# A change to a kernel

A Trainium2 kernel in raw Bass. Each change is traced through the code before it is run; then its result is given, and at the end why.

## The inputs

From the reference program:

~~~python
D_MODEL = 1024
BATCH = 1
SEQ = 1024
DEPTH = 2
DEC_BATCH = 8
DEC_SEQ = 4
PAST_LEN = 8192
PAGE_SIZE = 128
N_MIXERS = 2
BRANCH = D_MODEL
HEAD_DIM = 128
N_HEADS = BRANCH // HEAD_DIM
HEAD_DK = HEAD_DIM
HEAD_DV = HEAD_DIM
CONV_W = 3
HGRN_CHUNK = 64
N_CONV_LAYERS = (DEPTH + 1) // 2
N_HGRN_LAYERS = DEPTH // 2
RMS_EPS = 1e-6
LOG_F_FLOOR = -20.0
kernel_name = "hybrid_shortconv_hgrn2_decode_step"
_drawn_inputs = setup_inputs
def setup_inputs(seed: int = 0) -> dict:
    key = jax.random.key(seed)
    ks = jax.random.split(key, 11)
    E = BRANCH
    return {
        "x_prompt": jax.random.normal(ks[0], (BATCH, SEQ, D_MODEL), jnp.float32),
        "x_sample": jax.random.normal(ks[1], (DEC_BATCH, DEC_SEQ, D_MODEL), jnp.float32),
        "state_conv": jax.random.normal(ks[2], (N_CONV_LAYERS, DEC_BATCH, CONV_W - 1, E), jnp.float32),
        "state_hgrn": 0.5 * jax.random.normal(ks[3], (N_HGRN_LAYERS, DEC_BATCH, N_HEADS, HEAD_DK, HEAD_DV), jnp.float32),
        "norm_pre": 1.0 + 0.05 * jax.random.normal(ks[4], (DEPTH, D_MODEL), jnp.float32),
        "w_in": jax.random.normal(ks[5], (DEPTH, D_MODEL, 4 * E), jnp.float32) * D_MODEL ** -0.5,
        "conv_w": jax.random.normal(ks[6], (N_CONV_LAYERS, CONV_W, E), jnp.float32) * CONV_W ** -0.5,
        "hgrn_lb_logits": 0.5 * jax.random.normal(ks[7], (N_HGRN_LAYERS, E), jnp.float32),
        "hgrn_onorm": 1.0 + 0.05 * jax.random.normal(ks[8], (N_HGRN_LAYERS, HEAD_DV), jnp.float32),
        "w_out": jax.random.normal(ks[9], (DEPTH, E, D_MODEL), jnp.float32) * E ** -0.5,
        "norm_post": 1.0 + 0.05 * jax.random.normal(ks[10], (DEPTH, D_MODEL), jnp.float32),
    }
def setup_inputs(seed=0):
    import zlib
    import numpy as np
    out = dict(_drawn_inputs(seed))
    spreads = {}
    factors = {}
    for name, (base, spread) in spreads.items():
        noise = np.random.default_rng([zlib.crc32(name.encode()), seed]).standard_normal(out[name].shape)
        drawn = base * np.exp(spread * noise) if base else spread * noise
        out[name] = __import__('jax').numpy.asarray(drawn.astype(out[name].dtype))
    for name, factor in factors.items():
        out[name] = (out[name] * factor).astype(out[name].dtype)
    return out
~~~

## The kernel

This version passes the check below. Parts that the changes do not touch are left out, as marked.

~~~python
from contextlib import ExitStack
import concourse.bass as bass
from concourse import mybir
F32 = mybir.dt.float32
F32R = mybir.dt.float32r
U8 = mybir.dt.uint8
ALU = mybir.AluOpType
ACT = mybir.ActivationFunctionType
AX = mybir.AxisListType
P = 128
HP = P // 2
D = 1024
KT = D // P
NP = 1024
NB, NS = 8, 4
NSAMP = NB * NS
T = NP + NSAMP
CH = T // 3
NCH = 3
CK = NP // P
# ... lines 21 to 32 left out
HT, QT = T // 2, T // 4
NQ = 4
KH = KT // 2
# ... lines 36 to 39 left out
class Events:
    def __init__(self, sem, names):
        self.sem, self.names = sem, list(names)
        self.index = {n: k for k, n in enumerate(self.names)}
        self.cursor = 0
    def now(self, name):
        assert self.names[self.cursor % len(self.names)] == name, (name, self.names[self.cursor % len(self.names)])
        self.cursor += 1
        return self.sem
    def many(self, *names):
        for n in names:
            self.now(n)
        return self.sem, len(names)
    def at(self, round_, name):
        return round_ * len(self.names) + self.index[name] + 1
def build(nc, x_prompt, x_sample, state_conv, state_hgrn, norm_pre, w_in, conv_w, lb_logits, onorm,
          w_out, norm_post, y_prompt, y_sample, conv_p, conv_s, hgrn_p, hgrn_s):
    ctx = ExitStack()
    with ctx:
        def sb(name, shape, dt=F32):
            return ctx.enter_context(nc.sbuf_tensor(name, shape, dt))
        def sem(name):
            return ctx.enter_context(nc.semaphore(name))
# ... lines 63 to 69 left out
        arena = sb("arena", [P, ARENA])
# ... lines 71 to 79 left out
        B_OP = {"m1": operand(reg_a, 0), "m2": operand(reg_a, 1), "m6": operand(reg_a, 2), "m7": operand(reg_a, 3),
# ... lines 81 to 88 left out
        ident = sb("ident", [P, P])
        cst = sb("cst", [P, 65])
        PRE, POST, CW, LBL, ONRM = 0, 2 * KT, 4 * KT, 7 * KT, 8 * KT
# ... lines 92 to 117 left out
        UL = 2 + NP
# ... lines 119 to 145 left out
        r_Q, r_f, r_q, r_kr, r_vr, r_g = [pl.take(T) for _ in range(6)]
        r_vt = pl.take((CK + 1) * P)
# ... lines 148 to 188 left out
        def o_part(i, half):
            rows = (wraw[:, 0].rearrange("p k c -> p (k c)"), wraw[:, 1].rearrange("p k c -> p (k c)"), r_q, r_vr)[i]
            return rows[:, half * HALF:(half + 1) * HALF]
        bank = [ctx.enter_context(nc.psum_tensor(f"bank{i}", [P, 512], F32)) for i in range(8)]
# ... lines 193 to 200 left out
        pool_ev = Events(sem("pool_ev"), ["id0", "id"] + [f"m{m}{s}" for m in MASKED for s in "abc"]
                         + [f"b{g}{s}" for g in range(3) for s in "abc"]
                         + ["d0", "d1", "d2", "e0", "e1", "e2", "qb0", "as0"])
        S_AN = Events(sem("start_act_norm"), ["sq", "sd"])
        S_AT = Events(sem("start_act_split"), ["hi"])
        S_DN = Events(sem("start_dve_norm"), ["rs", "xn"])
        S_DT = Events(sem("start_dve_split"), ["ta", "tb"])
        S_LO = Events(sem("start_dve_lo"), ["lo"])
        T_DVE = Events(sem("sums_dve"), ["t1", "t3", "t2", "l7", "l6", "l5", "t4", "l4"])
        T_ACT = Events(sem("sums_act"), ["h5", "h7", "h6", "h4"])
        S_PE = Events(sem("start_pe"), ["ta", "tb"])
        eps_set = sem("eps_set")
        K_PE, K_DVE, K_ACT = sem("const_pe"), sem("const_dve"), sem("const_act")
        F_ACT = Events(sem("first_act"), [f"g{q}" for q in range(NQ)])
        F_DVE = Events(sem("first_dve"), ["st", "cw", "a0", "a1", "a2", "last", "o"])
        W_HI = Events(sem("block_hi"), PRODUCTS)
        W_LO = Events(sem("block_lo"), ["s3", "s1", "m1", "m2", "s2", "s4", "m6", "m7", "m5", "m4", "m3"])
        M_PE = Events(sem("block_product"), [f"{m}{q}" for m in PRODUCTS for q in range(2)])
        C_ACT = Events(sem("conv_act"), [f"{s}{side}{q}" for side in "ab" for s in ("m1", "u2", "m7") for q in range(2)]
                       + ["g1", "g0"])
        PAIR = [f"c{x}{{}}{q}" for x in ("11", "22", "21") for q in range(2)]
        C_DVE = Events(sem("conv_dve"), [n.format("a") for n in PAIR] + ["u0", "u10", "u11", "st", "cw", "a0", "a1", "a2", "last"]
                       + [n.format("b") for n in PAIR[0:2]] + ["acc0"] + [n.format("b") for n in PAIR[2:]])
        O_DVE = Events(sem("conv_out_dve"), ["acc10", "acc11", "oz", "o"])
        oc_hi, oc_lo = sem("conv_o_hi"), sem("conv_o_lo")
        tail_pe, tail_act = sem("state_pe"), sem("state_act")
        y_done, w_used, part_done, part_moved = sem("y_done"), sem("w_out_used"), sem("part_done"), sem("part_moved")
        A_PO = Events(sem("out_act"), ["s0", "s1", "sd1", "sq", "sd2"])
        V_PO = Events(sem("out_dve"), ["t0", "ms", "t1", "rs", "x1", "rs2", "xn"])
        P_TR = Events(sem("turn_pe"), ["ta", "tb"])
        V_TR = Events(sem("turn_dve"), ["ga", "gb", "lo"])
        A_TR = Events(sem("turn_act"), ["hi"])
        A_P2 = Events(sem("out2_act"), ["s0", "s1", "sd1"])
        V_P2 = Events(sem("out2_dve"), ["t0", "ms", "t1", "rs", "x"])
        first_half_x = sem("first_half_x")
        Q_PE = [Events(sem("sample_pe"), ["y", "n1", "n2", "tr"]), Events(sem("sample2_pe"), ["y", "n1"])]
        Q_ACT = [Events(sem("sample_act"), ["sq", "sd", "sq2", "sd2", "hi"]), Events(sem("sample2_act"), ["sq", "sd"])]
        Q_DVE = [Events(sem("sample_dve"), ["t", "rs", "x", "rs2", "xn", "g", "lo"]),
                 Events(sem("sample2_dve"), ["t", "rs", "x"])]
        same_set, smp_in = sem("same_row_set"), sem("sample_o_kept")
        smp_x_in, smp_g_in = [[sem(f"{n}{i}_in") for i in range(2)] for n in ("sample_x", "sample_g")]
        smp_kept, smp_out = sem("sample_x1_stored"), sem("sample_y_stored")
        out1_in = [sem(f"w_out1_in{k}") for k in range(2, KT)]
# ... lines 244 to 250 stand in the diff
                                     "sn0", "snew", "w64", "c64", "u64"]
                    + [f"s{c}" for c in range(CK)] + ["r0", "r1", "rs", "on0", "on1", "ons"])
        AR = Events(sem("rec_act"), ["gc", "vh", "vt", "kts", "os", "sqs", "kt", "sq0", "sq1", "sd"])
        pool_rec, pool_one, am_zero = sem("rec_pool"), sem("gate_ones"), sem("am_zero")
        E_ACT = Events(sem("last_head_act"), ["fa", "k", "qc"])
        ot_done, o_rdy, o_hi, o_lo = sem("ot_done"), sem("o_rdy"), sem("o_hi"), sem("o_lo")
        s0_in, s0_out, sp_out = sem("s0_in"), sem("s0_out"), sem("sp_out")
        g_in = sem("norm_post_in")
        xr_in = [sem(f"residual_in{i}") for i in range(3)]
        stored = [sem(f"rows_stored{i}") for i in range(3)]
        cout = sem("conv_out")
        NW1 = 4
        NW2, NW3 = NW1 + KT, NW1 + 5 * KT
        LOADED = 2 * (KT - 1)
        LOADED2 = LOADED - (KT - 2) // 2
        SLOT_W = (NW1 // 2 + 1 + LOADED) * 16
        G_IN2 = 4 * NQ
        G_OUT2 = G_IN2 + 4 * KT * NCH
        LASTP = 2 * (KT - 1) - 1
        J0_BANK = (0, 1, 2, 7)
        X_BANKS = ((6, 7), (0, 1))
        Y_BANKS, Z_BANKS = (2, 3), (4, 5)
        def wsrc(w, col):
            return w[:, bass.ds(col, P)].rearrange("(k p) c -> p k c", p=P)
        def emptied(n):
            return n + 1
        def bank_use(n):
            return n - KT
        MID = 6.5
        OUT_RAW = (wraw[:, 0], wraw[:, 1], *[r[:, 0:D].rearrange("p (k c) -> p k c", k=KT) for r in (r_q, r_vr, r_f)],
                   wraw[:, 0], wraw[:, 1], r_q[:, 0:D].rearrange("p (k c) -> p k c", k=KT))
        SLOT0, SLOT1 = (NW3 // 2 + 1 + LOADED2) * 16, ((NW3 + 1) // 2 + 1 + LOADED2) * 16
        OUT_LANDED = ((w_in_s[0], SLOT0), (w_in_s[1], SLOT1), (out_in_q, 16), (out_in_v, 16), (out_in_f, 16),
# ... lines 284 to 294 left out
        def _(sp):
# ... lines 296 to 366 left out
            for i in range(CK):
                if i == 0:
# ... lines 369 to 374 left out
                    for q in range(4):
                        cols, own = quarter(q)
                        sp.dma_start(x1_dram[NP:T, cols], smp_x[0][own, :]).then_inc(smp_kept, 16)
# ... lines 378 to 395 left out
            sp.wait_ge(PR.sem, PR.at(KT - 1, "vt"))
            load_out(3)
            sp.wait_ge(VR.sem, VR.at(KT - 1, "i1"))
            sp.wait_ge(AR.sem, AR.at(KT - 1, "gc"))
# ... lines 400 to 405 left out
            for q in range(4):
                cols, own = quarter(q)
                sp.dma_start(smp_x[1][own, :], x1_dram[NP:T, cols]).then_inc(smp_x_in[1], 16)
# ... lines 409 to 451 left out
        def _(pool):
            pool.memset(ident[:, :], 0.0).then_inc(pool_ev.now("id0"), 1)
            pool.wait_ge(pool_ev.sem, pool_ev.at(0, "id0"))
            pool.affine_select(out=ident[:, :], in_=ident[:, :], compare_op=ALU.not_equal, fill=1.0, base=0,
# ... lines 456 to 504 left out
        def _(pe):
            pe.wait_ge(pool_ev.sem, pool_ev.at(0, "id"))
            pe.wait_ge(vec_in, 5 * 16)
            nc.tensor.transpose(bank[7][:, 0:65], st_vec[0:65, :], ident[0:65, 0:65]).then_inc(K_PE, 1)
            pe.wait_ge(cst_in, 16)
            for k in range(KT):
                mm = nc.tensor.transpose(bank[6][:, k * 16:(k + 1) * 16], st_row[0:16, k * P:(k + 1) * P],
                                         ident[0:16, 0:16])
# ... lines 513 to 517 left out
            def turn_input(i):
# ... lines 519 to 522 left out
                for half in range(2):
                    for k in range(4):
                        kk = half * 4 + k
                        mm = nc.tensor.transpose(bank[pairs[i % 2][half]][:, k * P:k * P + r],
                                                 st_n[i % 2][0:r, kk * P:(kk + 1) * P], ident[0:r, 0:r])
# ... lines 528 to 554 left out
            def keep_busy(n):
                for k in range(n):
                    nc.tensor.transpose(bank[0][:, 0:P], ident[:, :], ident[:, :])
# ... lines 558 to 624 left out
            pe.wait_ge(C_DVE.sem, C_DVE.at(KT - 2, "last"))
            pe.wait_ge(C_DVE.sem, C_DVE.at(KT - 2, "u11"))
            for half in range(2):
                for k in range(4):
                    kk = half * 4 + k
                    mm = nc.tensor.transpose(bank[6 + half][0:18, k * P:(k + 1) * P],
                                             c_last[:, kk * 18:(kk + 1) * 18], ident[:, :])
# ... lines 632 to 654 left out
            def turn_rows(i):
# ... lines 656 to 661 left out
                for half, name in enumerate(("ta", "tb")):
                    for k in range(4):
                        kk = half * 4 + k
                        mm = nc.tensor.transpose(bank[6 + half][:, k * P:k * P + r],
                                                 o_n[i % 2][0:r, kk * P:(kk + 1) * P], ident[0:r, 0:r])
# ... lines 667 to 699 left out
            for cc in range(2):
                mm = nc.tensor.transpose(bank[7][:, (1 + cc) * P:(2 + cc) * P], smp_n[:, cc * P:(cc + 1) * P], ident[:, :])
# ... lines 702 to 709 left out
                        mm.then_inc(y_done, 1)
                    elif i == CK - 1 and k < 2:
                        mm.then_inc(w_used, 1)
                    if (i, k) in TURN:
                        turn_rows(TURN[i, k])
            h1, o1 = planes(reg_a), planes(reg_b)
            def tokens(c, n=P):
                return slice(c * P, c * P + n)
            def level(h, m):
                b = bank[3 + LEVELS.index(m) % 2]
                if m >= 32:
                    for i in range(NP // (2 * m)):
                        at, first = 2 * i * m, (i % 2 * m if m == HP else 0)
                        mm = nc.tensor.matmul(b[first:first + m, i * m:(i + 1) * m], r_K[:, at:at + m], r_Q[:, at + m:at + 2 * m],
                                              start=True, stop=True)
                else:
                    for i in range(2 * CK):
                        at, rows = i * HP, slice(i % 2 * HP, (i % 2 + 1) * HP)
                        rhs = r_Q[:, at:at + HP].rearrange("p (b two r) -> p b two r", two=2, r=m)[:, :, 1, :]
                        mm = nc.tensor.matmul(b[rows, i * HP // 2:(i + 1) * HP // 2].rearrange("p (b r) -> p b r", r=m),
                                              r_K[:, at:at + HP], rhs, start=True, stop=True)
                mm.then_inc(PR.now(f"L{m}"), 1)
            def turn_output(h):
                pe.wait_ge(VR.sem, VR.at(h, "ons"))
                for c in range(CK):
                    nc.tensor.transpose(bank[5 + c // 4][:, tokens(c % 4)], r_kt[:, tokens(c)], ident[:, :])
                nc.tensor.transpose(bank[7][:, 256:256 + P], r_kt[:, CK * P:], ident[:, :]).then_inc(ot_done, 1)
            def rec(h, s, last):
                if s == 0:
                    if last is not None:
                        turn_output(last)
                elif s == 1:
                    for c in range(NCH):
                        pe.wait_ge(bank_free[c], emptied(bank_use(NW2) + 2 + 4 * h))
# ... lines 744 to 751 stand in the diff
                    for i in range(2 * CK):
                        at, rows = i * HP, slice(i % 2 * HP, (i % 2 + 1) * HP)
                        nc.tensor.matmul(bank[3 + i // CK][rows, i % CK * HP:(i % CK + 1) * HP], r_K[:, at:at + HP],
# ... lines 755 to 760 stand in the diff
                    level(h, 8)
                elif s == 6:
                    pe.wait_ge(VR.sem, VR.at(h, "w8"))
                    level(h, 16)
                    pe.wait_ge(AR.sem, AR.at(h, "kts"))
                    pe.wait_ge(VR.sem, VR.at(h, "kl"))
                    pe.wait_ge(s0_in, h * 16 + 16)
                    for odd in range(2):
                        for g in range(NG):
                            b = 2 * g + odd
                            at = b * GR + (0 if odd else NS)
                            mm = nc.tensor.matmul(bank[7][group_rows(g), 0:P], r_qb[:, at:at + GR], r_s[:, tokens(b)],
                                                  start=not odd, stop=False)
                    for g in range(NG):
                        mm = nc.tensor.matmul(bank[7][group_rows(g), 0:P], r_as[:, g * GR:(g + 1) * GR],
                                              r_vt[:, CK * P:], start=False, stop=True)
                    mm.then_inc(PR.now("os"), 1)
                    pe.wait_ge(AR.sem, AR.at(h, "vt"))
                    for half in range(2):
                        mm = nc.tensor.matmul(bank[5 + half][:, :], kv_stk[0:STK, CK * P:],
                                              kv_stk[0:STK, half * 512:(half + 1) * 512], start=True, stop=True)
                    mm.then_inc(PR.now("us"), 1)
                elif s == MID:
                    pe.wait_ge(VR.sem, VR.at(h, "w16"))
# ... lines 785 to 788 left out
                elif s == 8:
                    pe.wait_ge(VR.sem, VR.at(h, "w64"))
                    for c in range(CK):
                        mm = nc.tensor.transpose(bank[5 + c // 4][:, tokens(c % 4)], r_K[:, tokens(c)], ident[:, :])
                    mm.then_inc(PR.now("kt"), 1)
                elif s == 9:
                    pe.wait_ge(AR.sem, AR.at(h, "kt"))
                    for c in range(CK):
                        mm = nc.tensor.matmul(bank[5 + c // 4][:, tokens(c % 4)], r_kt[:, tokens(c)], r_vt[:, tokens(c)],
                                              start=True, stop=True)
                    mm.then_inc(PR.now("u"), 1)
                elif s == 10:
                    pe.wait_ge(VR.sem, VR.at(h, f"s{CK - 1}"))
                    for c in range(CK):
                        dst = bank[3 + c // 4][:, tokens(c % 4)]
                        mm = nc.tensor.matmul(dst, r_am[:, tokens(c)], r_vt[:, tokens(c)], start=True, stop=(c == 0))
                        if c:
                            mm = nc.tensor.matmul(dst, r_Q[:, tokens(c)], r_s[:, tokens(c - 1)], start=False, stop=True)
                        if c % 4 == 3:
                            mm.then_inc(PR.now(f"o{c // 4}"), 1)
# ... lines 809 to 822 left out
            def iteration(j, last):
                base = NW2 - 1 + 4 * j
                for t in range(4):
                    runs = list(tile(base + t, (1 + t) % 2, bank_use(base + t)))
                    for c in range(NCH):
                        runs[c](mid=(lambda: rec(j - 1, MID, last)) if 3 * t + c == 7 else None)
                        rec(j - 1, 3 * t + c, last)
# ... lines 830 to 841 left out
            def high(k, which=(HH, LH)):
                pe.wait_ge(w_hi, NW3 + k + 1)
                if LH in which:
                    pe.wait_ge(o_lo, k + 1)
                else:
                    pe.wait_ge(o_hi, k + 1)
                for n in range(NCH):
                    if k == 0:
                        pe.wait_ge(bank_free[n], emptied(bank_use(NW3)))
                    terms(n, k, which)
            def low(k, which=(HL,)):
                pe.wait_ge(w_lo, NW3 + k + 1)
                if LH in which:
                    pe.wait_ge(o_lo, k + 1)
                for n in range(NCH):
                    mm = terms(n, k, which)
                    if k == KT - 2:
                        mm.then_inc(part_done, 1)
            def part(n, moved):
                pe.wait_ge(part_moved, moved)
                for k in range(KT - 1):
                    mm = terms(n, k, (HH, HL, LH))
                mm.then_inc(part_done, 1)
            runs = list(tile(NW3 - 1, 1, bank_use(NW3 - 1)))
            H = KT - 1
            for s in range(2):
                runs[s]()
                rec(H, s, KT - 2)
            runs[2]()
            high(0)
            low(0)
            rec(H, 3, KT - 2)
            for k in (1, 2):
                high(k)
                low(k)
            high(3)
            high(4)
            rec(H, 5, KT - 2)
            high(5)
            rec(H, 6, KT - 2)
            high(6, (HH,))
            rec(H, MID, KT - 2)
            low(3)
            rec(H, 7, KT - 2)
            pe.wait_ge(VR.sem, VR.at(H, "c32"))
            for k in range(KT - 2):
                terms(3, k, (HH, LH, HL) if k < 4 else (HH, LH))
            terms(3, KT - 2, (HH,))
            low(4)
            low(5)
            low(KT - 2, (LH, HL))
            for k in (4, 5):
                terms(3, k, (HL,))
            terms(3, KT - 2, (LH, HL)).then_inc(part_done, 1)
            part(4, 1)
            rec(H, 8, KT - 2)
            part(5, 2)
            rec(H, 9, KT - 2)
            part(6, 3)
            pe.wait_ge(part_moved, 4)
            rec(H, 10, KT - 2)
# ... lines 903 to 933 left out
        def _(act):
            A = nc.scalar.activation
            def split_hi(s, half, used, dst=None):
                act.wait_ge(w_in_s[s], (half + LOADED2) * 16)
                act.wait_ge(proj_done, used)
                A(wsplit[:, s, 0] if dst is None else dst, wraw[:, s], ACT.Copy).then_inc(w_hi, 1)
# ... lines 940 to 949 left out
            def first_hi(t):
# ... lines 951 to 953 left out
                A(wsplit[:, t % 2, 0], wraw[:, t % 2], ACT.Copy).then_inc(w_hi, 1)
            def token_hi(q):
                act.wait_ge(S_DT.sem, S_DT.at((2, 4, 6, 8)[q], "tb"))
                for kk in range(2):
                    ins = A(B_OP[(("m1", "m4"), ("m2", "m3"))[kk][q // 2]][0][:, :, q % 2 * QT:(q % 2 + 1) * QT],
                            h_raw[:, kk * KH:(kk + 1) * KH, q * QT:(q + 1) * QT], ACT.Copy)
                ins.then_inc(S_AT.now("hi"), 1)
            us = c_u[:, UL:].rearrange("p (b s) -> p b s", b=NB)
            def first_v(q):
                act.wait_ge(proj_done, 2 * q + 1)
                b = (0, 2)[q % 2]
                a, e = q * QT, min((q + 1) * QT, NP)
                ins = A(c_u[:, 2 + a:2 + e], bank[b][:, 0:e - a], ACT.Copy)
                if q == NQ - 1:
                    ins = A(us[:, :, 2:], bank[b][:, e - a:QT].rearrange("p (b s) -> p b s", b=NB), ACT.Copy)
                ins.then_inc(bank_free[b], 1)
# ... lines 970 to 990 left out
            def sums_hi(name, event, dst):
# ... lines 992 to 995 left out
                A(B_OP[dst][0], h_raw[:, kk * KH:(kk + 1) * KH, tt * HT:(tt + 1) * HT],
                  ACT.Copy).then_inc(T_ACT.now(name), 1)
            def block_hi(p, name, first=False):
# ... lines 999 to 1010 left out
                A(w_block(name)[0], A_RAW[name], ACT.Copy).then_inc(W_HI.now(name), 1)
# ... lines 1012 to 1023 left out
            def move(j, what, s, banks, product, dst, guard):
                p = 2 * j - 2 + "ab".index(s)
                for q in range(2):
# ... lines 1027 to 1029 left out
                    A(dst[:, q * QT:(q + 1) * QT], bank[banks[q]][:, 0:QT], ACT.Copy).then_inc(C_ACT.now(f"{what}{s}{q}"), 1)
            def conv_pair(j, side, first=False, last=False):
# ... lines 1032 to 1034 left out
                following = not (last and side)
# ... lines 1036 to 1083 left out
            def conv_o_hi(k):
# ... lines 1085 to 1089 left out
                A(planes(reg_a)[0][:, k, 0:NP], o_raw[:, k * T:k * T + NP], ACT.Copy).then_inc(oc_hi, 1)
                if k % 4 == 3:
                    A(smp_o[:, (k - 3) * NSAMP:(k + 1) * NSAMP].rearrange("p (k s) -> p k s", k=4),
                      h_raw[:, k - 3:k + 1, NP:], ACT.Copy).then_inc(smp_in, 1)
            def out_hi(k):
# ... lines 1095 to 1099 left out
                A(wout_tile(reg_b, k)[0].rearrange("p (k c) -> p k c", k=KT), OUT1_RAW[k], ACT.Copy).then_inc(w_hi, 1)
# ... lines 1101 to 1105 left out
            for side in range(2):
                conv_pair(KT - 1, side, last=True)
# ... lines 1108 to 1111 left out
            for half in range(2):
                act.wait_ge(tail_pe, 2)
                A(c_last18[0:18, half * 512:(half + 1) * 512], bank[6 + half][0:18, :], ACT.Copy).then_inc(tail_act, 1)
# ... lines 1115 to 1135 left out
            def turned_hi(i):
                r = rows_of(i)
                act.wait_ge(V_TR.sem, V_TR.at(i, "gb"))
                A(planes(reg_a)[0][:, :, i * P:i * P + r], o_tr[i % 2].rearrange("p (k t) -> p k t", k=KT)[:, :, 0:r],
                  ACT.Copy).then_inc(A_TR.now("hi"), 1)
            def evac(kind, c, done, h):
# ... lines 1142 to 1150 left out
                elif kind == "v":
                    A(r_vr[:, cols], src, ACT.Copy).then_inc(bank_free[c], 1)
# ... lines 1153 to 1164 left out
            for i in range(CK):
                r = rows_of(i)
                act.wait_ge(V_PO.sem, V_PO.at(i, "ms"))
                root(i, "ms", "sd", r).then_inc(A_PO.now("sd1"), 1)
                if i == 0:
                    sample_root(0, 7, 1, "sd2", "n2")
                if i == CK - 2:
                    for m in range(2):
                        act.wait_ge(w_used, m + 1)
                        split_hi(m, (NW2 + m) // 2 + 1, G_IN2)
                act.wait_ge(V_PO.sem, V_PO.at(i, "x1"))
                square(o_x[i % 3][0:r, :], o_n[i % 2], A_PO, "sq", col(i, "ms2"), r)
                act.wait_ge(A_PO.sem, A_PO.at(i, "sq"))
                root(i, "ms2", "sd2", r).then_inc(A_PO.now("sd2"), 1)
                if i:
                    turned_hi(i - 1)
                if i == 1:
                    act.wait_ge(Q_DVE[0].sem, Q_DVE[0].at(0, "g"))
                    A(planes(reg_a)[0][:, :, NP:], smp_h.rearrange("p (k s) -> p k s", k=KT),
                      ACT.Copy).then_inc(Q_ACT[0].now("hi"), 1)
                if i + 1 < CK:
                    squares_y(i + 1)
                else:
                    act.wait_ge(smp_kept, 64)
                    evac("v", 0, G_IN2 + 1, None)
            turned_hi(CK - 1)
            def turn_hi(h):
                act.wait_ge(o_rdy, h + 1)
                A(reg_b[:, bass.ds(h * 2 * T, NP)], r_o[:, 0:NP], ACT.Copy).then_inc(o_hi, 1)
            states = r_s.rearrange("p (b v) -> p b v", b=NB)
            def rec(h, s, last):
                if s == 0:
                    if last is not None:
                        act.wait_ge(ot_done, last + 1)
                    act.wait_ge(VR.sem, VR.at(h, "tt"))
                    gates = r_f.rearrange("p (b n) -> p b n", n=B8)
                    two = r_tt[:, :].rearrange("p (b n) -> p b n", n=B4)
                    for dst, n, src in ((r_gk, 2, gates[:, :, 3]), (r_gk, 1, two[:, :, 1]),
                                        (r_gq, 4, gates[:, :, 4]), (r_gq, 5, two[:, :, 2])):
                        ins = A(dst.rearrange("p (b n) -> p b n", n=B8)[:, :, n], src, ACT.Copy)
                    ins.then_inc(AR.now("gc"), 1)
                elif s == 1:
                    if last is None:
                        act.wait_ge(V_TR.sem, V_TR.at(CK - 1, "lo"))
                    else:
                        act.wait_ge(sp_out, h * 16)
# ... lines 1211 to 1221 stand in the diff
                    A(kv_stk[0:STK, CK * P:], bank[7][0:STK, 0:P], ACT.Copy).then_inc(AR.now("kts"), 1)
                elif s == 6:
                    act.wait_ge(PR.sem, PR.at(h, "os"))
                    A(r_os[:, :], bank[7][:, 0:P], ACT.Copy).then_inc(AR.now("os"), 1)
                    act.wait_ge(AR.sem, AR.at(h, "os"))
                    A(bank[7][:, P:2 * P], r_os[:, :], ACT.Square,
                      accum_out=small[:, CK:CK + 1]).then_inc(AR.now("sqs"), 1)
                elif s == 7:
                    act.wait_ge(VR.sem, VR.at(h, "snew"))
                    act.dma_start(hgrn_s[0, :, bass.ds(h, 1)].rearrange("b h k v -> k (b h) v"), states).then_inc(s0_out, 16)
                elif s == 8:
                    act.wait_ge(PR.sem, PR.at(h, "kt"))
                    for half in range(2):
                        ins = A(r_kt[:, half * 512:(half + 1) * 512], bank[5 + half][:, :], ACT.Copy)
                    ins.then_inc(AR.now("kt"), 1)
                elif s == 10:
                    act.wait_ge(PR.sem, PR.at(h, "o1"))
                    for half in range(2):
                        A(r_sq[:, half * 512:(half + 1) * 512], bank[3 + half][:, :], ACT.Square).then_inc(AR.now(f"sq{half}"), 1)
                    act.wait_ge(VR.sem, VR.at(h, "r1"))
                    A(small[:, 16:17 + CK], small[:, 0:CK + 1], ACT.Sqrt, bias=eps[:, :], scale=1.0 / P).then_inc(AR.now("sd"), 1)
                    act.wait_ge(VR.sem, VR.at(h, f"s{CK - 1}"))
                    act.dma_start(hgrn_p[0, 0, bass.ds(h, 1)].rearrange("h k v -> k (h v)"),
                                  r_s[:, (CK - 1) * P:]).then_inc(sp_out, 16)
# ... lines 1246 to 1256 left out
            def iteration(j, last):
                for t, kind in enumerate("qzvf"):
                    for c in range(NCH):
                        if c == 0:
                            split_hi(t % 2, 2 * j + (NW2 + t) // 2 + 1, G_IN2 - 3 + 3 * t + 12 * j)
                        evac(kind, c, G_IN2 - 3 + 3 * t + c + 1 + 12 * j, j - 1)
                        rec(j - 1, 3 * t + c, last)
            iteration(1, None)
            with act.Fori(2, KT) as j:
                iteration(j, j - 2)
            def move_parts(first, last):
                for n in range(first, last):
                    act.wait_ge(part_done, n + 1)
                    A(o_part(n // 2, n % 2), bank[(0, 1, 2, 3, 0, 1, 2, 0)[n]][:, :], ACT.Copy).then_inc(part_moved, 1)
            def split_out(k):
                act.wait_ge(*OUT_LANDED[k])
                act.wait_ge(proj_done, G_OUT2 if k else G_OUT2 - 3)
                A(wout_tile(reg_a, k)[0].rearrange("p (k c) -> p k c", k=KT), OUT_RAW[k], ACT.Copy).then_inc(w_hi, 1)
            act.wait_ge(VR.sem, VR.at(KT - 1, "lb"))
            for c in range(NCH):
                act.wait_ge(bank_free[c], emptied(bank_use(NW2) + 3 + 4 * (KT - 1)))
            A(r_f, r_f, ACT.Identity, bias=lbh[:, 0:1], scale=lbh[:, 1:2]).then_inc(E_ACT.now("fa"), 1)
            split_out(0)
            A(r_K, r_kr, ACT.Identity, scale=lbh[:, 1:2]).then_inc(E_ACT.now("k"), 1)
            A(r_Q, r_q, ACT.Copy).then_inc(E_ACT.now("qc"), 1)
            H = KT - 1
            for s in range(2):
                rec(H, s, KT - 2)
# ... lines 1285 to 1291 stand in the diff
            rec(H, 6, KT - 2)
            move_parts(0, 3)
            rec(H, 7, KT - 2)
            move_parts(3, 4)
            act.wait_ge(w_lo, NW3 + KT)
            move_parts(4, 5)
            rec(H, 8, KT - 2)
            move_parts(5, 7)
            rec(H, 10, KT - 2)
            move_parts(7, 8)
            turn_hi(KT - 1)
            act.wait_ge(o_lo, KT)
            def squares_2(n):
                i = ORDER2[n]
                r = rows_of(i)
                if n >= 2:
                    act.wait_ge(V_P2.sem, V_P2.at(n - 2, "ms"))
                    act.wait_ge(A_P2.sem, A_P2.at(n - 2, "s1"))
                for half in range(2):
                    act.wait_ge(y_done, CK + n + 1 + (half if n == CK - 1 else 0))
                    if i < PARTS:
                        act.wait_ge(V_Y.sem, V_Y.at(i, f"y{half}"))
                    src = o_part(i, half) if i < PARTS else bank[2 * (n % 4) + half]
                    square(src[0:r, :], o_n[n % 2][:, half * HALF:(half + 1) * HALF], A_P2,
# ... lines 1316 to 1328 left out
        def _(dve):
# ... lines 1330 to 1350 left out
            def token_lo(q):
                dve.wait_ge(S_AT.sem, S_AT.at(q, "hi"))
                cols = slice(q % 2 * QT, (q % 2 + 1) * QT)
                for kk in range(2):
                    op = B_OP[(("m1", "m4"), ("m2", "m3"))[kk][q // 2]]
                    ins = V.tensor_tensor(op[1][:, :, cols], h_raw[:, kk * KH:(kk + 1) * KH, q * QT:(q + 1) * QT],
                                          op[0][:, :, cols].bitcast(F32), ALU.subtract)
                ins.then_inc(S_LO.now("lo"), 1)
            us = c_u[:, UL:].rearrange("p (b s) -> p b s", b=NB)
            accs = c_acc[:, NP:].rearrange("p (b s) -> p b s", b=NB)
            def first_u(q):
# ... lines 1362 to 1364 left out
                a, e = q * QT, min((q + 1) * QT, NP)
                ins = V.tensor_tensor(c_u[:, 2 + a:2 + e], c_u[:, 2 + a:2 + e], bank[b][:, 0:e - a], ALU.mult)
                if q == NQ - 1:
                    ins = V.tensor_tensor(us[:, :, 2:], us[:, :, 2:], bank[b][:, e - a:QT].rearrange("p (b s) -> p b s", b=NB),
                                          ALU.mult)
                ins.then_inc(bank_free[(2 * q + 1) % 4], 1)
# ... lines 1371 to 1406 left out
            def taps(j, ev, round_):
                V.tensor_copy(us[:, :, 0:2], c_st[:, bass.ds(j * 2 * NB, 2 * NB)]
                              .rearrange("p (b w) -> p b w", b=NB)).then_inc(ev.now("st"), 1)
                for w in range(3):
                    ins = V.tensor_copy(c_w[:, w:w + 1], cst[:, bass.ds(j + CW + w * KT, 1)])
                ins.then_inc(ev.now("cw"), 1)
                dve.wait_ge(ev.sem, ev.at(round_, "cw"))
                V.tensor_scalar(c_acc[:, 0:NP], c_u[:, 0:NP], c_w[:, 0:1], None, ALU.mult)
                V.tensor_scalar(accs, us[:, :, 0:NS], c_w[:, 0:1], None, ALU.mult).then_inc(ev.now("a0"), 1)
                for w in (1, 2):
                    dve.wait_ge(ev.sem, ev.at(round_, f"a{w - 1}"))
                    V.scalar_tensor_tensor(c_acc[:, 0:NP], c_u[:, w:w + NP], c_w[:, w:w + 1], c_acc[:, 0:NP],
                                           ALU.mult, ALU.add)
                    V.scalar_tensor_tensor(accs, us[:, :, w:w + NS], c_w[:, w:w + 1], accs, ALU.mult,
                                           ALU.add).then_inc(ev.now(f"a{w}"), 1)
                V.tensor_copy(c_last[:, bass.ds(j * 18, 2)], c_u[:, NP:NP + 2])
                V.tensor_copy(c_last[:, bass.ds(j * 18 + 2, 16)].rearrange("p (b w) -> p b w", b=NB),
                              us[:, :, NS:]).then_inc(ev.now("last"), 1)
# ... lines 1425 to 1429 left out
            def block_sums(p, *names):
                for name in names:
                    if name == "s3":
                        dve.wait_ge(w_in_s[0], 16 * p + 48)
                        dve.wait_ge(w_in_s[1], 16 * p + 48)
                        ins = V.tensor_tensor(S3, A11, A21, ALU.subtract)
                    elif name == "s1":
                        dve.wait_ge(W_LO.sem, W_LO.at(p, "s3"))
                        ins = V.tensor_tensor(A21, A21, A22, ALU.add)
                    elif name == "s2":
                        dve.wait_ge(W_LO.sem, W_LO.at(p, "m2"))
                        ins = V.tensor_tensor(A11, A21, A11, ALU.subtract)
                    else:
                        dve.wait_ge(W_LO.sem, W_LO.at(p, "s2"))
                        ins = V.tensor_tensor(A12, A12, A11, ALU.subtract)
                    ins.then_inc(W_LO.now(name), 1)
# ... lines 1446 to 1497 left out
            def conv_o_lo(k):
                dve.wait_ge(oc_hi, k + 1)
                hi, lo = planes(reg_a)
                V.tensor_tensor(lo[:, k, 0:NP], o_raw[:, k * T:k * T + NP], hi[:, k, 0:NP].bitcast(F32),
# ... lines 1502 to 1518 left out
            def conv_pair(j, side, first=False, last=False):
# ... lines 1520 to 1522 left out
                following = not (last and side)
# ... lines 1524 to 1530 left out
                else:
                    for q in range(2):
                        dve.wait_ge(M_PE.sem, M_PE.at(p - 1, f"m3{q}"))
                        a, e = HT + q * QT, min(HT + (q + 1) * QT, NP)
                        bk = bank[X_BANKS[0][q]]
                        ins = V.tensor_tensor(c_u[:, 2 + a:2 + e], bk[:, 0:e - a], c_gate[:, a:e], ALU.mult)
                        if q:
                            ins = V.tensor_tensor(us[:, :, 2:], bk[:, e - a:QT].rearrange("p (b s) -> p b s", b=NB),
                                                  c_gate[:, e:].rearrange("p (b s) -> p b s", b=NB), ALU.mult)
                        ins.then_inc(C_DVE.now(f"u1{q}"), 1)
# ... lines 1541 to 1576 left out
            for side in range(2):
                conv_pair(KT - 1, side, last=True)
# ... lines 1579 to 1586 left out
            def set_same_row(layer):
                V.tensor_reduce(same_row[:, 0:NSAMP], ident[:, :].rearrange("p (q s) -> p s q", q=4), AX.X,
# ... lines 1589 to 1603 left out
            def sample_next(step):
# ... lines 1605 to 1616 left out
                else:
                    hh, hl = planes(reg_a)
                    dve.wait_ge(Q_ACT[0].sem, Q_ACT[0].at(0, "hi"))
                    V.tensor_tensor(hl[:, :, NP:], smp_h.rearrange("p (k s) -> p k s", k=KT),
                                    hh[:, :, NP:].bitcast(F32), ALU.subtract).then_inc(ev.now("lo"), 1)
# ... lines 1622 to 1693 left out
            def level(h, m):
                dve.wait_ge(VR.sem, VR.at(h, f"u{m // 2}"))
                dve.wait_ge(PR.sem, PR.at(h, f"L{m}"))
                nb = NP // (2 * m)
                kl, _ = pairs(r_K[:, 0:NP], m)
                _, qr = pairs(r_Q[:, 0:NP], m)
                tt = r_tt[:, 0:NP // 2].rearrange("p (b two r) -> p b two r", two=2, r=m // 2)[:, :, :, 0]
# ... lines 1701 to 1704 left out
                if m == HP:
                    dst = r_am[0:m, :].rearrange("p (c two t) -> p c two t", two=2, t=P)[:, :, :, m:]
                    for odd in range(2):
                        src = b[odd * m:(odd + 1) * m, :].rearrange("p (c two t) -> p c two t", two=2, t=m)
                        ins = V.tensor_copy(dst[:, :, odd], src[:, :, odd])
                elif m >= 32:
                    for i in range(64 // m):
                        rows, cols = slice(2 * i * m, (2 * i + 1) * m), slice((2 * i + 1) * m, (2 * i + 2) * m)
                        dst = r_am[rows, :].rearrange("p (c t) -> p c t", c=CK)[:, :, cols]
                        ins = V.tensor_copy(dst, b[0:m, :].rearrange("p (c t) -> p c t", c=CK)[:, :, i * m:(i + 1) * m])
                else:
# ... lines 1716 to 1718 left out
                    ins = V.copy_predicated(dst, mask.unsqueeze(1).broadcast_to(shape),
                                            b[:, :].rearrange("p (c b r) -> p c b r", c=CK, r=m))
                ins.then_inc(VR.now(f"c{m}"), 1)
# ... lines 1722 to 1725 left out
            def prepare(h, final=False):
# ... lines 1727 to 1729 left out
                V.tensor_copy(r_vt[:, CK * P:CK * P + STK].rearrange("p (g t) -> p g t", g=3),
                              r_vr[:, NP:].unsqueeze(1).broadcast_to([P, 3, NSAMP])).then_inc(VR.now("v3"), 1)
                if final:
# ... lines 1733 to 1739 left out
                V.tensor_scalar(r_f, r_f, F_FLOOR, None, ALU.max).then_inc(*VR.many(*(("qc", "k", "fa", "f") if final else ("f",))))
                dve.wait_ge(VR.sem, VR.at(h, "f"))
                V.tensor_tensor(r_tt[:, :], every(r_f, 2, 0), every(r_f, 2, 1), ALU.mult).then_inc(VR.now("tt"), 1)
            def gate(h):
                dve.wait_ge(ot_done, h + 1)
                for a, b, src in ((0, 512, bank[5][:, :]), (512, NP, bank[6][:, :])):
                    V.scalar_tensor_tensor(r_o[:, a:b], src, cst[:, ONRM:ONRM + 1], r_g[:, a:b], ALU.mult, ALU.mult)
                grouped = bank[7][:, 256:256 + P].rearrange("p (g n) -> p g n", g=NG)[:, :, 0:GR]
                V.scalar_tensor_tensor(smp_o[:, bass.ds(h * NSAMP, NSAMP)].rearrange("p (g n) -> p g n", g=NG), grouped, cst[:, ONRM:ONRM + 1],
                                       r_g[:, NP:].rearrange("p (g n) -> p g n", g=NG), ALU.mult, ALU.mult).then_inc(o_rdy, 1)
            def turn_lo(h):
                dve.wait_ge(o_hi, h + 1)
                V.tensor_tensor(reg_b[:, bass.ds(h * 2 * T + T, NP)], r_o[:, 0:NP], reg_b[:, bass.ds(h * 2 * T, NP)].bitcast(F32),
# ... lines 1753 to 1757 left out
            def rec(h, s, last, final=False):
# ... lines 1759 to 1761 left out
                if s == 0:
                    if final:
                        dve.wait_ge(E_ACT.sem, E_ACT.at(0, "k"))
                    if last is not None:
                        gate(last)
# ... lines 1767 to 1781 left out
                elif s == 1:
                    dve.wait_ge(VR.sem, VR.at(h, "i1"))
                    dve.wait_ge(AR.sem, AR.at(h, "gc"))
                    dve.wait_ge(pool_one, h + 1)
                    if final:
                        dve.wait_ge(E_ACT.sem, E_ACT.at(0, "qc"))
                    V.tensor_tensor(r_kq, r_kq, arena[:, 0:2 * T], ALU.mult).then_inc(VR.now("kq"), 1)
                    dve.wait_ge(PR.sem, PR.at(h, "vt"))
                    dve.wait_ge(AR.sem, AR.at(h, "vh"))
# ... lines 1791 to 1793 left out
                    V.tensor_copy(r_vt[0:NSAMP, CK * P:], bank[7][0:NSAMP, P:2 * P]).then_inc(VR.now("vs"), 1)
                    if last is not None and not final:
                        turn_lo(last)
                elif s == 3:
                    dve.wait_ge(PR.sem, PR.at(h, "dg"))
# ... lines 1799 to 1801 left out
                    for half in range(2):
                        ins = V.copy_predicated(r_am[:, half * 512:(half + 1) * 512].rearrange("p (c t) -> p c t", c=4),
                                                mask8[:, :].unsqueeze(1).broadcast_to([P, 4, P]),
                                                bank[3 + half][:, :].rearrange("p (c t) -> p c t", c=4))
                    ins.then_inc(VR.now("am"), 1)
# ... lines 1807 to 1809 left out
                    for i, ap in enumerate((r_Q, r_K)):
                        whole = ap[:, 0:NP].rearrange("p (b n) -> p b n", n=B8)
                        V.tensor_tensor(whole, whole, every(quads[:, 0:NP // B4], 2, i).unsqueeze(2)
                                        .broadcast_to([P, NP // B8, B8]), ALU.mult)
                        own = ap[:, NP:].rearrange("p (b two n) -> p b two n", two=2, n=B4)[:, :, i]
                        ins = V.tensor_tensor(own, own, every(quads[:, NP // B4:], 2, i).unsqueeze(2)
                                              .broadcast_to([P, NB // 2, B4]), ALU.mult)
                    ins.then_inc(VR.now("w4"), 1)
                    dve.wait_ge(VR.sem, VR.at(h, "w4"))
                    tl, tr = [every(r_tt[:, 0:NP // 2], B4, 2 * i) for i in range(2)]
                    V.tensor_tensor(tl, tl, tr, ALU.mult).then_inc(VR.now("u4"), 1)
                    V.tensor_copy(r_qb[:, NS:].rearrange("p (b two s) -> p b two s", two=2, s=NS)[:, :, 0],
                                  r_Q[:, NP:].rearrange("p (b s) -> p b s", b=NB)).then_inc(VR.now("qb"), 1)
                    dve.wait_ge(pool_rec, h + 1)
                    V.tensor_copy(k_stk[:, 0:STK].rearrange("p (g t) -> p g t", g=3),
                                  r_K[:, NP:].unsqueeze(1).broadcast_to([P, 3, NSAMP])).then_inc(VR.now("k3c"), 1)
                elif 5 <= s <= 6:
                    if s == 5:
                        dve.wait_ge(AR.sem, AR.at(h, "kts"))
# ... lines 1829 to 1832 left out
                elif s == 7:
                    level(h, 32)
                    if final:
                        turn_lo(last)
                        for k in (4, 5, 6):
                            out2_lo(k)
                    dve.wait_ge(PR.sem, PR.at(h, "us"))
                    dve.wait_ge(VR.sem, VR.at(h, "u2"))
                    st = r_s.rearrange("p (b v) -> p b v", b=NB)
                    tot = r_tt[:, NP // 2:].rearrange("p (b two) -> p b two", two=2)[:, :, 0]
# ... lines 1843 to 1848 left out
                elif s == 9:
                    dve.wait_ge(PR.sem, PR.at(h, "u"))
                    dve.wait_ge(s0_out, h * 16 + 16)
                    for c in range(CK):
                        cols = slice(c * P, (c + 1) * P)
                        src = bank[5 + c // 4][:, (c % 4) * P:(c % 4 + 1) * P]
                        if c == 0:
                            ins = V.tensor_copy(r_s[:, cols], src)
                        else:
                            dve.wait_ge(VR.sem, VR.at(h, f"s{c - 1}"))
                            ins = V.scalar_tensor_tensor(r_s[:, cols], r_s[:, (c - 1) * P:c * P], r_tt[:, c * 64:c * 64 + 1],
                                                         src, ALU.mult, ALU.add)
                        ins.then_inc(VR.now(f"s{c}"), 1)
                elif s == 10:
                    for half in range(2):
                        dve.wait_ge(AR.sem, AR.at(h, f"sq{half}"))
                        V.tensor_reduce(small[:, 4 * half:4 * half + 4], r_sq[:, half * 512:(half + 1) * 512]
                                        .rearrange("p (c v) -> p c v", c=4), AX.X, ALU.add).then_inc(VR.now(f"r{half}"), 1)
                    dve.wait_ge(AR.sem, AR.at(h, "sd"))
# ... lines 1868 to 1889 left out
            def iteration(j, last):
                prepare(j - 1)
                for t, kind in enumerate("qzvf"):
                    for c in range(NCH):
# ... lines 1894 to 1897 left out
                        rec(j - 1, 3 * t + c, last)
# ... lines 1899 to 1906 left out
            for s in range(12):
                rec(KT - 1, s, KT - 2, True)
# ... lines 1909 to 1930 left out
_OUTS = [(1, NP, D), (NB, NS, D), (1, 1, 2, D), (1, NB, 2, D), (1, 1, KT, P, P), (1, NB, KT, P, P)]
# ... lines 1932 to 1946 left out
~~~

## The check

Each version is built for the chip and then run in the instruction-level simulator with its race detector on. The run must end, and the outputs must be finite and agree with the reference within bounds. A version can fail by a data race, a semaphore race, a deadlock, NaN or inf, wrong values, a read of memory that it has not written, or a refusal by the build. The simulator fills memory that was never written with NaN and refuses most reads of bytes that still belong to an earlier tile. The race detector takes semaphore waits and drains, with what follows from them, as order. Queue order serves between TensorE's matmuls and transposes, except in the row-tile case below; on another engine it does not order a compute instruction's write after an earlier compute instruction's read, whatever the distance. It also counts as data races, when nothing orders them, two engines on one PSUM bank and 32-partition quadrant, reads included; two matmuls from different row tiles of one tiling mode into one bank and quadrant; and two Pool instructions in which different Q7 cores both read or both write the same 16 partitions, the cores being counted from each operand's start partition. A wait on an engine's compute instruction covers its earlier compute instructions. Most reads of SBUF or PSUM bytes last written under another tensor's name are refused, padding included.

## Change 1, to the kernel above

~~~diff
--- before.py
+++ after.py
@@ -244,7 +244,7 @@
         again_in = sem("w_out2_again")
         V_Y = Events(sem("out2_sum"), ["y0", "y1"])
         q_sig, z_sig = sem("q_sig"), sem("z_sig")
-        PR = Events(sem("rec_pe"), ["vt", "dg", "kst", "L8", "L16", "os", "us", "L32", "L64",
+        PR = Events(sem("rec_pe"), ["vt", "dg", "v2", "kst", "L8", "L16", "os", "us", "L32", "L64",
                                     "kt", "u", "o0", "o1"])
         VR = Events(sem("rec_dve"), ["lb", "v3", "qc", "k", "fa", "f", "tt", "g4", "g3", "ri", "i3", "i2", "i1", "kq",
                                      "vl", "vs", "u2", "am", "as", "w4", "u4", "qb", "k3c", "kl", "w8", "c8", "u8", "w16", "c16", "u16", "w32", "c32", "u32", "ss",
@@ -744,8 +744,8 @@
                     if last is not None:
                         pe.wait_ge(o_rdy, last + 1)
                     pe.wait_ge(VR.sem, VR.at(h, "v3"))
-                    for c in range(CK):
-                        nc.tensor.transpose(bank[5 + c // 4][:, tokens(c % 4)], r_vr[:, tokens(c)], ident[:, :])
+                    for c in range(CK // 2):
+                        nc.tensor.transpose(bank[5][:, tokens(c)], r_vr[:, tokens(c)], ident[:, :])
                     nc.tensor.transpose(bank[7][0:STK, 128:256], r_vt[:, CK * P:CK * P + STK], ident[:, :]).then_inc(PR.now("vt"), 1)
                 elif s == 3:
                     pe.wait_ge(VR.sem, VR.at(h, "vs"))
@@ -755,6 +755,9 @@
                                          r_Q[:, at:at + HP], start=True, stop=True)
                     nc.tensor.matmul(bank[7][0:NSAMP, 0:NSAMP], r_K[:, NP:], r_Q[:, NP:], start=True,
                                      stop=True).then_inc(PR.now("dg"), 1)
+                    for c in range(CK // 2, CK):
+                        mm = nc.tensor.transpose(bank[6][:, tokens(c - CK // 2)], r_vr[:, tokens(c)], ident[:, :])
+                    mm.then_inc(PR.now("v2"), 1)
                 elif s == 5:
                     pe.wait_ge(VR.sem, VR.at(h, "k3c"))
                     nc.tensor.transpose(bank[7][0:STK, 0:P], k_stk[:, 0:STK], ident[:, :]).then_inc(PR.now("kst"), 1)
@@ -1211,11 +1214,12 @@
                     act.dma_start(states, state_hgrn[0, :, bass.ds(h, 1)].rearrange("b h k v -> k (b h) v")).then_inc(s0_in, 16)
                     act.wait_ge(PR.sem, PR.at(h, "vt"))
                     A(v_stk[0:STK, :], bank[7][0:STK, P:2 * P], ACT.Copy).then_inc(AR.now("vh"), 1)
-                    for half in range(2):
-                        ins = A(r_vt[:, half * 512:(half + 1) * 512], bank[5 + half][:, :], ACT.Copy)
-                    ins.then_inc(AR.now("vt"), 1)
+                    A(r_vt[:, 0:512], bank[5][:, :], ACT.Copy)
                     if last is not None:
                         turn_hi(last)
+                elif s == 3:
+                    act.wait_ge(PR.sem, PR.at(h, "v2"))
+                    A(r_vt[:, 512:NP], bank[6][:, :], ACT.Copy).then_inc(AR.now("vt"), 1)
                 elif s == 5:
                     act.wait_ge(PR.sem, PR.at(h, "kst"))
                     act.wait_ge(pool_rec, h + 1)
@@ -1285,7 +1289,10 @@
             for c in range(NCH):
                 act.wait_ge(proj_done, G_OUT2 - 3 + c + 1)
                 A(r_g[:, c * CH:(c + 1) * CH], bank[c][:, 0:CH], ACT.Silu).then_inc(bank_free[c], 1)
-            for k in range(1, 7):
+            for k in range(1, 3):
+                split_out(k)
+            rec(H, 3, KT - 2)
+            for k in range(3, 7):
                 split_out(k)
             rec(H, 5, KT - 2)
             split_out(7)
~~~

### Trace

1. The diff, hunk by hunk.
- `PR` gains the event "v2" between "dg" and "kst", so a round has 14 names instead of 13.
- PE, `rec` s == 1: only the transposes of chunks 0..3 from `r_vr` into bank 5 remain ahead of "vt".
- PE, s == 3: after "dg", chunks 4..7 of `r_vr` go to bank 6, and the last one increments "v2".
- ACT, s == 1: only `r_vt[:, 0:512]` is copied, with no increment. A new s == 3 branch waits for "v2", copies bank 6 to `r_vt[:, 512:NP]`, and increments "vt" of `AR`.
- ACT, final part: `split_out(1..2)`, then `rec(H, 3, KT - 2)`, then `split_out(3..6)`.

2. Do the event cursors agree with issue order? PE issues vt (s 1), dg and v2 (s 3), kst and L8 (s 5), L16 (s 6), and so on, which is the order of the list. ACT issues gc, vh, vt (now s 3), kts (s 5), which is the unchanged `AR` list. `Events.now` asserts hold. The printed waits on `PR` use `at`, so they move with the list: "vt" of round h is 14h + 1, "dg" 14h + 2, "v2" 14h + 3. The round for h = 7 has vt at 99, dg at 100, v2 at 101.

3. Is the s == 3 branch reached in every round? The ACT `iteration` calls `rec(j - 1, 3 * t + c, last)` for all s from 0 to 11, so s = 3 comes at t = 1, c = 0. The final round did not call s = 3 before; the diff adds the call. PE already calls `rec(H, 3, KT - 2)` there. Every round increments each event once.

4. Can the new ACT wait deadlock in the final round? ACT waits for 101 on `PR` after `split_out(2)`. Before it, PE runs `runs[2]()`, `high(0)`, `low(0)`, then the "vs" wait. `high(0)` needs `w_hi` NW3 + 1, given by `split_out(0)`, and `bank_free` given by the Silu copies, both ahead of the wait in ACT's stream. `low(0)` needs a DVE subtraction of the same tile. "vs" needs PR "vt" and AR "vh", both from s == 1. Nothing in the printed chain needs `split_out(3)` or later. No cycle appears; some DVE lines are left out.

5. Does anyone use bank 6 between s == 1 and s == 3? `turn_output` fills bank 6 at s == 0, and `gate` reads it on DVE. PE waits `o_rdy >= last + 1` at s == 1 before the transposes, and the s == 3 transposes come later on the same engine, so that read is finished. The next PE write to bank 6 is "us" at s == 6, behind `pe.wait_ge(AR.sem, AR.at(h, "vt"))`, whose increment now sits on the bank 6 copy. A wait on that instruction covers the earlier bank 5 copy too. Both banks are ordered.

6. Does anybody read `r_vt` before both halves are there? The readers of these two halves are "u" at s == 9 and the outputs at s == 10, both after PE's AR "vt" wait at s == 6. The write into `r_vt[:, 512:NP]` must follow the previous round's reads at s == 10; ACT's wait for v2 of this round covers those earlier PE instructions. This closes. The first copy, without an increment, is covered by later increments on ACT.

7. What else uses `r_vr`, whose second half is now read later? In the loop, the writer is `evac("v", ...)`: `A(r_vr[:, cols], src, ACT.Copy)`, at t = 2, s = 6 to 8 of the same iteration. ACT passes the v2 wait at s = 3 first, so for h = 0 or a middle h = 3 (v2 at 14·3 + 3 = 45) the PE reads are finished before the overwrite. In the loop the old contents are safe.

8. In the final round `r_vr` has another writer. `OUT_RAW` is `(wraw[:, 0], wraw[:, 1], r_q, r_vr, r_f, ...)`, so entry 3 is `r_vr[:, 0:D]`, columns 0..1023, with landing semaphore `out_in_v`. The sync engine does `sp.wait_ge(PR.sem, PR.at(KT - 1, "vt"))` followed by `load_out(3)`. Does that wait still cover all reads of `r_vr`? Before the change, "vt" came behind all eight transposes, so it did. Now 99 covers only chunks 0..3. Chunks 4..7 are read by `nc.tensor.transpose(bank[6][:, tokens(c - CK // 2)], r_vr[:, tokens(c)], ident[:, :])` with c = 4..7, columns 512..1023, and are signalled at 101.

9. Could another order save this? For the DMA to follow the reads, the sync queue would have to wait for PR at 101 or for something after it. The printed wait just ahead is 99, and the following waits, VR "i1" and AR "gc", belong to s == 0 and come after `load_out(3)`. The body of `load_out` is left out. For the opposite order, PE would have to wait for the DMA, which would destroy the values anyway; it waits only for VR "vs" at s == 3. PE also has `runs[2]`, `high(0)`, `low(0)` and the diagonal matmuls between the signals, so the DMA has ample time to land first. The Trainium skill's DMA page says waits for a DMA happen on the issuing sequencer before dispatch, so the DMA may start as soon as 99 is seen. The read and the write of `r_vr` columns 512..1023 are unordered.

10. Remaining: the transposes read SBUF and write a full 128-partition fp32 tile to PSUM, legal for TensorE, and ACT reads PSUM and writes SBUF. `split_out(3)` reads the loaded `r_vr` after `out_in_v`, and ACT has passed v2 by then, but this orders the reader of the new data and not the DMA write.

11. Weighing: the loop rounds, banks, cursors and ACT placement close. The last round leaves `load_out(3)` overwriting `r_vr[:, 512:1024]` with only "vt" awaited, against the moved PE reads signalled by "v2". The race exists on every schedule and should be reported before values are compared. Wrong values would be its consequence. The forecast is a data race.

Verdict before the run: it fails with a data race (chance of passing: 4 in 100).

### Result

The version failed with a data race.

~~~text
RaceCondition: Single-core race (core 0)
READ(arena) without proper synchronization with prior op WRITE(arena) that updates w_out_in_v to 16, but this READ only waited on w_out_in_v >= 0. The prior op is SDMA packets on HWDGE queue of SP (qSPDynamicHW) engines 0,1,2,3,4,5,6,7,8,9,10,11,12,13,14,15 (#122 on engine 0).
Prior Instruction I-269 :  SP DMACopy wait:S[rec_pe]>=99 out=[dt.float32@arena_set+7456:[[11800, 128], [1, 1024]]] in=[dt.float32@in_w_out_set+1441792:[[1024, 128], [1, 1024]]] queue=qSPDynamicHW mode=Copy oob_is_err=True cce_op=AluOpType.bypass single_packet=False ant_dge_precooked=True  update:S[w_out_in_v]+=16
Current Instruction I-3771 :  PE Matmult out=[dt.float32@bank6_set:[[512, 128], [1, 128]]] in=[dt.float32@ident_set:[[128, 128], [1, 128]], dt.float32@arena_set+7968:[[11800, 128], [1, 128]]] start_tensor_calc=True stop_tensor_calc=True is_transpose=True tile_size=(128, 128) tile_position=(0, 0) 
~~~

## Trying a fix

Step 8 found this: I-269 is `load_out(3)`, issued at rec_pe 99, writing 1024 columns from arena+7456. I-3771 reads from +7968, 512 columns in, so it is chunk 4's moved transpose. The sync queue must wait for "v2", 101.

~~~diff
--- before.py
+++ after.py
@@ -394,5 +394,5 @@
             sp.wait_ge(w_lo, NW3 + 1)
             load_out(5)
-            sp.wait_ge(PR.sem, PR.at(KT - 1, "vt"))
+            sp.wait_ge(PR.sem, PR.at(KT - 1, "v2"))
             load_out(3)
             sp.wait_ge(VR.sem, VR.at(KT - 1, "i1"))
~~~

At 101 all eight transposes have read `r_vr`, so the load follows them. The risk is a deadlock: the sync queue stands longer. PE reaches "v2" through `high(0)`, `low(0)` and "vs", which need `split_out(0)` but not the later splits, and `split_out(3)` comes after ACT's own "v2" wait. No cycle shows in printed lines. A left-out load or another reader hidden by the first race remains possible. Chance of passing: 88 in 100.

The patched version passed the check.

The run confirms that moving the wait to "v2" removes the race and that the longer wait does not deadlock, on the simulator only; the patched version was not run on a chip. The patch cures the fault and keeps the whole change. It gives up the overlap of `load_out(3)` with PE's work between "vt" and "v2"; what SP issues behind that load now follows "v2" too. The wait need not be on "v2" itself: an event ordered after it, such as ACT's "vt" of the same round, would order the load too.

## Why change 1 failed

The deciding rule is the code's: one wait frees the whole buffer, so its event must follow the last read of it. Before the change, all eight transposes preceded "vt". A chip could be harmed: the DMA page says that the issuing sequencer waits and then dispatches, so nothing holds the write back. Weights could then be transposed in place of head 7's values for chunks 4 to 7; that outcome was not run.

The trace in hindsight. The forecast of a data race was right, and step 8 decided it. Step 9 rested on a guess, "ample time to land first", and on the left-out body of `load_out`; the message bears out both, since the load carries only the wait on "vt" and its write preceded the read. Step 4 rested partly on left-out DVE lines. The failing run stopped at the late transposes and could not test it; the patched version ran to the end, so the ACT wait on "v2" causes no deadlock there.

To carry over. When part of a group of reads moves behind the event that signalled the whole group, look up every wait on that event, on DMA queues too and in the last round separately, and check whether it releases an overwrite of the bytes now read later.
